# A change to a kernel

A Trainium2 kernel in Tile. Each change is traced through the code before it is run; then its result is given, and at the end why.

## The inputs

From the reference program:

~~~python
D_MODEL = 1024
BATCH = 1
SEQ = 512
DEPTH = 1
EPS = 1e-6
A_GROUPS = 8
A_GROUP_DIM = D_MODEL // A_GROUPS
A_WIDTH = A_GROUPS * A_GROUP_DIM
CHUNK = 128
B_HEADS = 8
B_HEAD_DIM = D_MODEL // 16
B_V_DIM = 2 * B_HEAD_DIM
QK_WIDTH = B_HEADS * 2 * B_HEAD_DIM
B_WIDTH = B_HEADS * B_V_DIM
Q_BLOCK = 128
IN_COLS = 2 * A_WIDTH + 2 * QK_WIDTH + B_WIDTH
N_GROUPS = 4
EXPERTS_PER_GROUP = 8
N_EXPERTS = N_GROUPS * EXPERTS_PER_GROUP
TOP_K = 2
D_EXPERT = D_MODEL // 4
MOE_BLOCK = 128
CHUNK_2 = 64
SB_BLOCK = 128
DN_HEADS = 4
DN_DK = 128
DN_DV = 128
DN_CONV = 4
SB_HEADS = 8
SB_DH = 64
DN_WIDTH = DN_HEADS * DN_DV
SB_WIDTH = SB_HEADS * SB_DH
N_BRANCH = 2
A_QKV1 = 2 * DN_HEADS * DN_DK + DN_WIDTH
A_Z1 = A_QKV1 + DN_WIDTH
A_B1 = A_Z1 + DN_HEADS
A_A1 = A_B1 + DN_HEADS
B_QKV1 = A_A1 + 3 * SB_WIDTH
B_Z1 = B_QKV1 + SB_WIDTH
G1 = B_Z1 + N_BRANCH * D_MODEL
PROJ_WIDTH = G1
_drawn_inputs = setup_inputs
def setup_inputs(seed=0):
    out = dict(first_inputs(seed))
    for name, value in second_inputs(seed + 1).items():
        if name != "x":
            out[name + "_2"] = value
    return out
def setup_inputs(seed=0):
    import zlib
    import numpy as np
    out = dict(_drawn_inputs(seed))
    spreads = {}
    factors = {'v_norm_g': 3.841,
     'b_s': 3.051,
     'q_norm_g': 4.395,
     'k_norm_g': 2.943,
     'lambda_k1': 5.281,
     'lambda_q2': 5.657,
     'sub_norm_g': 4.047,
     'b_gate': 3.865,
     'b_rg': 6.009,
     'b_re': 4.889,
     'norm_gain_2': 5.877,
     'b_gate_2': 8.0,
     'dn_out_gain_2': 8.0,
     'sb_q_gain_2': 8.0,
     'sb_k_gain_2': 8.0}
    for name, (base, spread) in spreads.items():
        noise = np.random.default_rng([zlib.crc32(name.encode()), seed]).standard_normal(out[name].shape)
        drawn = base * np.exp(spread * noise) if base else spread * noise
        out[name] = __import__('jax').numpy.asarray(drawn.astype(out[name].dtype))
    for name, factor in factors.items():
        out[name] = (out[name] * factor).astype(out[name].dtype)
    return out
~~~

## The kernel

This version passes the check below. Parts that the changes do not touch are left out, as marked.

~~~python
import math
from contextlib import ExitStack, nullcontext
import concourse.bass as bass
import concourse.tile as tile
from concourse import mybir
from concourse._compat import with_exitstack
from concourse.masks import make_identity
F = mybir.dt.float32
R = mybir.dt.float32r
I32 = mybir.dt.int32
BF = mybir.dt.bfloat16
AF = mybir.ActivationFunctionType
OP = mybir.AluOpType
AX = mybir.AxisListType
PSUM = bass.MemoryType.PSUM
P = 128
EPS = 1e-6
NEG = -1.0e30
class Ctx:
    pass
def rsqrt_newton(K, out, src, scale, n, tag):
    nc = K.nc
    v = K.sm.tile([P, n], F, name=f"rv_{tag}", tag=f"rv{tag}")
    y = K.sm.tile([P, n], F, name=f"ry_{tag}", tag=f"ry{tag}")
    t = K.sm.tile([P, n], F, name=f"rt_{tag}", tag=f"rt{tag}")
    nc.vector.tensor_scalar(v, src, scale, EPS, op0=OP.mult, op1=OP.add)
    ti = t.bitcast(I32)
    nc.vector.tensor_scalar(ti, v.bitcast(I32), 1, None, op0=OP.logical_shift_right)
    nc.vector.tensor_scalar(y.bitcast(I32), ti, -1.0, float(0x5F3759DF), op0=OP.mult, op1=OP.add)
    for it in range(3):
        nc.vector.scalar_tensor_tensor(t, y, -0.5, y, op0=OP.mult, op1=OP.mult)
        nc.vector.tensor_mul(t, t, v)
        dst = out if it == 2 else y
        nc.vector.scalar_tensor_tensor(dst, t, 1.5, y, op0=OP.add, op1=OP.mult)
def split_scaled(K, H, L, src, gain):
    K.nc.scalar.activation(H, src, AF.Copy, scale=gain)
    K.nc.vector.scalar_tensor_tensor(L, src, gain, H.bitcast(F), op0=OP.mult, op1=OP.subtract)
def split_plain(K, H, L, src):
    K.nc.scalar.copy(H, src)
    K.nc.vector.tensor_sub(L, src, H.bitcast(F))
# ... lines 41 to 43 left out
        raw = K.wp.tile([P, 4, width], F, name=f"raw_{name}_{q}", tag="raw", bufs=K.nraw)
# ... lines 45 to 47 left out
def dense(K, xs, W, n0, nk, evac, name, stationary="x", width=512):
    nc = K.nc
    raws = load_w(K, W, n0, width, nk, name)
    acc = [K.psd.tile([P, 512], F, name=f"acc_{name}_{t}", tag="acc") for t in range(4)]
    for k in range(0, nk, 2):
        wH = K.wp.tile([P, 2, width], R, name=f"wH_{name}_{k}", tag="wH", bufs=K.nwh)
        wL = K.wp.tile([P, 2, width], R, name=f"wL_{name}_{k}", tag="wL", bufs=K.nwh)
        split_plain(K, wH, wL, raws[k // 4][:, k % 4:k % 4 + 2])
        for kk in range(2):
            d = k + kk
            H, L = xs(d)
            for t in range(4):
                ts = slice(t * P, t * P + P)
                s, e = d == 0, d == nk - 1
                if stationary == "x":
                    nc.tensor.matmul(acc[t][:, :width], H[:, ts], wH[:, kk], start=s, stop=False)
                    nc.tensor.matmul(acc[t][:, :width], H[:, ts], wL[:, kk], start=False, stop=False)
                    nc.tensor.matmul(acc[t][:, :width], L[:, ts], wH[:, kk], start=False, stop=e)
                else:
                    nc.tensor.matmul(acc[t], wH[:, kk, ts], H, start=s, stop=False)
                    nc.tensor.matmul(acc[t], wH[:, kk, ts], L, start=False, stop=False)
                    nc.tensor.matmul(acc[t], wL[:, kk, ts], H, start=False, stop=e)
    for t in range(4):
        evac(t, acc[t])
def transpose_x(K, x, rcol, gcol, hs, name):
    nc = K.nc
    src = [K.t8.tile([P, 4, 512], F, name=f"xn_{name}{n}", tag="t8") for n in range(2)]
# ... lines 75 to 77 left out
    for d in range(8):
        ps = K.psb.tile([P, 512], F, name=f"psT_{name}_{d}", tag="b", bufs=3)
        for t in range(4):
            nc.tensor.transpose(ps[:, t * P:t * P + P], src[d // 4][:, t, (d % 4) * P:(d % 4) * P + P], K.ident)
        H, L = hs(d)
        split_scaled(K, H, L, ps, gcol[:, d:d + 1])
def row_rms(K, src, out, name):
    nc = K.nc
    ss = K.sm.tile([P, 4, 2], F, name=f"ss_{name}", tag="ss")
    for t in range(4):
        for half in range(2):
            junk = K.sp.tile([P, 512], F, name=f"junk_{name}_{half}_{t}", tag="junk", bufs=2)
# ... lines 90 to 103 left out
        K.c_off[key] = (cols, off)
        off += n
    ps = K.psb.tile([P, P], F, name=f"ps_cc{name}", tag="b", bufs=3)
    nc.tensor.transpose(ps, rows, K.ident)
    nc.vector.tensor_copy(cols, ps)
def consts_early(K, I):
    K.ident = K.cp.tile([P, P], F, name="ident")
    make_identity(K.nc, K.ident)
    K.c_off = {}
# ... lines 113 to 115 left out
    K.cc = colf
# ... lines 117 to 129 left out
def first_attention(K, I, hs, filler):
# ... lines 131 to 133 left out
    for j, nm in enumerate(("lambda_q1", "lambda_k1", "lambda_q2", "lambda_k2")):
# ... lines 135 to 138 left out
    nc.vector.tensor_reduce(ls, lp, axis=AX.X, op=OP.add)
# ... lines 140 to 144 left out
    base = K.cp.tile([P, 512], F, name="alibi")
    nc.vector.tensor_copy(base, base_i)
    nc.gpsimd.affine_select(out=base, in_=base, pattern=[[-1, 512]], base=384, channel_multiplier=1,
                            compare_op=OP.is_ge, fill=NEG)
    K.o_tok = []
    def load_half(hh):
        tok = {}
        ssq = {}
        for nm, n0 in (("q", 2048), ("k", 3072)):
            T = K.t8.tile([P, 4, 512], F, name=f"{nm}tok{hh}", tag="t8")
            ss = K.sm.tile([P, 4, 8], F, name=f"ss{nm}{hh}")
            def ev(t, acc, T=T, ss=ss, nm=nm):
                nc.scalar.copy(T[:, t], acc)
                junk = K.sp.tile([P, 512], F, name=f"jk{nm}{hh}{t}", tag="junk", bufs=2)
# ... lines 159 to 161 left out
            r = K.sm.tile([P, 32], F, name=f"r{nm}{hh}")
            rsqrt_newton(K, r, ss.rearrange("p a b -> p (a b)"), 1.0 / 64, 32, f"{nm}{hh}")
            for t in range(4):
                v = T[:, t].rearrange("p (g d) -> p g d", d=64)
                nc.vector.tensor_mul(v, v, r[:, 8 * t:8 * t + 8].unsqueeze(2).to_broadcast((P, 8, 64)))
            tok[nm] = T
        V = K.t8.tile([P, 4, 512], F, name=f"vtok{hh}", tag="t8")
        def evv(t, acc):
            if t % 2:
                nc.scalar.copy(V[:, t], acc)
            else:
# ... lines 173 to 179 stand in the diff
        for i, (src, g) in enumerate(((Q, "gq"), (Kt, "gk"))):
            ps = K.psb.tile([P, 512], F, name=f"psqk{h}_{i}", tag="b", bufs=3)
            for t in range(4):
                nc.tensor.transpose(ps[:, t * P:t * P + P], src[:, t, cs], K.ident)
            split_scaled(K, qk[:, 2 * i], qk[:, 2 * i + 1], ps, K.cc(g))
        bias = K.sp.tile([P, 512], F, name=f"bias{h}", tag="bias", bufs=2)
        nc.vector.tensor_scalar_mul(bias, base, 2.0 ** -(h + 1))
        s = K.sp.tile([P, 2, 1280], F, name=f"s{h}", tag="s", bufs=2)
        mx = K.sm.tile([P, 4, 2], F, name=f"mx{h}", tag="mx", bufs=2)
        sums = K.sm.tile([P, 2, 4], F, name=f"sums{h}", tag="sums", bufs=2)
        offs = [0, 128, 384, 768]
        for b in range(4):
            Ln = P * (b + 1)
            for c in range(2):
                rs = slice(64 * c, 64 * c + 64)
# ... lines 195 to 197 left out
                nc.tensor.matmul(ps[:, :Ln], qk[rs, 0, bs], qk[rs, 3, :Ln], start=False, stop=False)
                nc.tensor.matmul(ps[:, :Ln], qk[rs, 1, bs], qk[rs, 2, :Ln], start=False, stop=True)
                nc.vector.tensor_tensor_reduce(
                    out=s[:, c, offs[b]:offs[b] + Ln], in0=ps[:, :Ln], in1=bias[:, 512 - Ln:],
                    op0=OP.add, op1=OP.max, scale=1.0, scalar=-3.0e38, accum_out=mx[:, b, c:c + 1])
        nc.vector.tensor_scalar_mul(mx, mx, -1.0)
        for b in range(4):
            for c in range(2):
                sl = s[:, c, offs[b]:offs[b] + P * (b + 1)]
                nc.scalar.activation(sl, sl, AF.Exp, bias=mx[:, b, c:c + 1], accum_out=sums[:, c, b:b + 1])
        rec = K.sm.tile([P, 2, 4], F, name=f"rec{h}", tag="rec", bufs=2)
# ... lines 209 to 214 stand in the diff
            nc.vector.scalar_tensor_tensor(s[:, 0, sl], s[:, 1, sl], coef[:, b:b + 1], s[:, 0, sl],
                                           op0=OP.mult, op1=OP.add)
            pst = K.psb.tile([P, 4, P], F, name=f"psaT{h}_{b}", tag="b", bufs=3)
            for kb in range(b + 1):
                nc.tensor.transpose(pst[:, kb], s[:, 0, offs[b] + kb * P:offs[b] + kb * P + P], K.ident)
            aT = K.sp.tile([P, 4, P], F, name=f"aT{h}_{b}", tag="aT", bufs=2)
            if b % 2:
                nc.scalar.copy(aT[:, :b + 1], pst[:, :b + 1])
            else:
                nc.vector.tensor_copy(aT[:, :b + 1], pst[:, :b + 1])
            for kb in range(b + 1):
                nc.tensor.matmul(pso[:, b], aT[:, kb], V[:, kb, cs], start=(kb == 0), stop=(kb == b))
        nc.vector.tensor_mul(O[:, :, cs], pso, rec[:, 0].unsqueeze(2).to_broadcast((P, 4, P)))
    def finish(hh, O):
        ss = K.sm.tile([P, 4, 4], F, name=f"sso{hh}")
        for t in range(4):
            junk = K.sp.tile([P, 512], F, name=f"jo{hh}{t}", tag="jo", bufs=1)
# ... lines 232 to 238 left out
    def yb_half(hh, O):
        H = K.t8.tile([P, 4, 512], R, name=f"ybH{hh}", tag="t8")
        L = K.t8.tile([P, 4, 512], R, name=f"ybL{hh}", tag="t8")
        for j in range(4):
            ps = K.psb.tile([P, 512], F, name=f"psyb{hh}{j}", tag="b", bufs=3)
            for t in range(4):
                nc.tensor.transpose(ps[:, t * P:t * P + P], O[:, t, j * P:j * P + P], K.ident)
            split_scaled(K, H[:, j], L[:, j], ps, K.cc("gsub"))
        return H, L
    halves = []
    tok = load_half(0)
    for hh in range(2):
        p0 = K.tc.cur_priority
        if hh == 0:
            nxt = load_half(1)
        else:
            nxt = filler()
# ... lines 256 to 263 stand in the diff
    return halves, nxt
def gate_values(K, I, hs):
    nc = K.nc
    Vs = []
    for n in range(2):
        V = K.t8.tile([P, 4, 512], F, name=f"va{n}", tag="t8")
        ss = K.sm.tile([P, 4, 4], F, name=f"ssva{n}")
        def ev(t, acc):
            nc.scalar.copy(V[:, t], acc)
            junk = K.sp.tile([P, 512], F, name=f"jva{n}{t}", tag="junk", bufs=2)
            nc.scalar.activation(junk, acc, AF.Square)
            nc.vector.tensor_reduce(ss[:, t], junk.rearrange("p (g d) -> p g d", d=P), axis=AX.X, op=OP.add)
        dense(K, hs, I["w_in"][0], 1024 + 512 * n, 8, ev, f"va{n}")
        r = K.sm.tile([P, 16], F, name=f"rva{n}")
        rsqrt_newton(K, r, ss.rearrange("p a b -> p (a b)"), 1.0 / P, 16, f"va{n}")
        for t in range(4):
            v = V[:, t].rearrange("p (g d) -> p g d", d=P)
            nc.vector.tensor_mul(v, v, bcast3(r[:, 4 * t:4 * t + 4], P))
        Vs.append(V)
    return Vs
# ... lines 284 to 291 stand in the diff
        for g in range(4):
            nc.tensor.transpose(ps[:, g], wb[:, 0, 4 * q + g], K.ident)
        nc.scalar.copy(wsT[:, 4 * q:4 * q + 4], ps)
    nc.gpsimd.affine_select(out=wsT, in_=wsT, pattern=[[0, 8], [1, P]], base=0, channel_multiplier=-1,
                            compare_op=OP.is_ge, fill=0.0)
    ya = []
    for n in range(2):
        z = K.sp.tile([P, 4, 512], F, name=f"z{n}", tag="s", bufs=2)
        for gg in range(4):
# ... lines 301 to 307 left out
        H = K.t8.tile([P, 4, 512], R, name=f"yaH{n}", tag="t8")
        L = K.t8.tile([P, 4, 512], R, name=f"yaL{n}", tag="t8")
# ... lines 310 to 333 left out
def split_merged(K, ms, bkey):
    out = []
    for n in range(2):
        H = K.t8.tile([P, 4, 512], R, name=f"mH_{bkey}{n}", tag="t8")
        L = K.t8.tile([P, 4, 512], R, name=f"mL_{bkey}{n}", tag="t8")
# ... lines 339 to 344 left out
def first_block(K, I, dbg):
    nc = K.nc
    xs = []
    xr = I["x"][0].rearrange("(t p) d -> p t d", p=P)
    for half in range(2):
        t = K.t8.tile([P, 4, 512], F, name=f"x{half}", tag="t8")
# ... lines 351 to 357 left out
    for half in range(2):
        h.append((K.t8.tile([P, 4, 512], R, name=f"hH{half}", tag="t8"),
                  K.t8.tile([P, 4, 512], R, name=f"hL{half}", tag="t8")))
    hs = sel(h)
# ... lines 362 to 368 left out
        for br, (ys, Wu) in enumerate(((ya, "w_up_a"), (yb, "w_up_b"))):
# ... lines 370 to 374 left out
def out_and_logits(K, I, m, xr):
# ... lines 376 to 378 left out
    nc.scalar.dma_start(wr[:, :, 4:36], I["w_re"][0].rearrange("(c p) n -> p c n", p=P))
    nc.vector.tensor_mul(wr, wr, bcast3(K.cc("g2", 0, 8), 36))
    K.br = K.cp.tile([P, 36], F, name="br")
    nc.scalar.dma_start(K.br[:, 0:4], I["b_rg"].to_broadcast((P, 4)))
    nc.scalar.dma_start(K.br[:, 4:36], I["b_re"].to_broadcast((P, 32)))
    K.g2b = K.t8r.tile([P, 1024], F, name="g2b", tag="t8r")
    nc.scalar.dma_start(K.g2b, I["norm2_g"].to_broadcast((P, 1024)))
    K.h2d = K.dp.tile([512, 1024], F, name="x1d")
    K.ss2 = K.sm.tile([P, 4, 2], F, name="ss_n2")
# ... lines 388 to 394 stand in the diff
            dense(K, sel(m), I["w_out"][0], 512 * n, 8, ev, f"o1{n}")
        xT = K.t8.tile([P, 4, 512], F, name=f"x1T{n}", tag="t8")
        for d in range(4):
            ps = K.psb.tile([P, 512], F, name=f"psx1T{n}{d}", tag="b", bufs=3)
            for t in range(4):
                nc.tensor.transpose(ps[:, t * P:t * P + P], xo[:, t, d * P:d * P + P], K.ident)
            if d % 2:
                nc.scalar.copy(xT[:, d], ps)
            else:
                nc.vector.tensor_copy(xT[:, d], ps)
        for t in range(4):
            junk = K.sp.tile([P, 512], F, name=f"jn2{n}{t}", tag="jo", bufs=1)
# ... lines 407 to 416 left out
        K.lgh = lgh
# ... lines 418 to 420 left out
def router(K):
# ... lines 422 to 440 left out
    V = nc.vector
# ... lines 442 to 451 left out
        V.tensor_reduce(mx, src, axis=AX.X, op=OP.max)
        V.tensor_tensor(oh, src, bc(mx.unsqueeze(2), (4, n)), op=OP.is_equal)
        V.tensor_mul(oh, oh, bc(jf[:, :n].unsqueeze(1), (4, n)))
        fi = tmp(4)
        V.tensor_reduce(fi, oh, axis=AX.X, op=OP.min)
        V.tensor_tensor(oh, oh, bc(fi.unsqueeze(2), (4, n)), op=OP.is_equal)
# ... lines 458 to 463 left out
    V.tensor_reduce(gate, eg, axis=AX.X, op=OP.add)
# ... lines 465 to 473 left out
    V.scalar_tensor_tensor(le8b, oh1, NEG, le8, op0=OP.mult, op1=OP.add)
# ... lines 475 to 481 left out
    K.cw = K.cp.tile([P, 2, 4], F, name="cw")
# ... lines 483 to 497 left out
    nc.gpsimd.affine_select(out=U[:, 0], in_=U[:, 0], pattern=[[1, P]], base=0, channel_multiplier=-1,
                            compare_op=OP.is_gt, fill=0.0)
# ... lines 500 to 505 left out
    K.mxi = K.cp.tile([P, 1], I32, name="mxi")
    V.tensor_copy(K.mxi, mxc)
    K.posm = K.cp.tile([P, 4, 32], F, name="posm")
# ... lines 509 to 516 left out
    K.mh = K.cp.tile([P, 2], F, name="mh")
    V.tensor_scalar(K.mh[:, 0:1], pf, 64.0, None, op0=OP.is_lt)
    V.tensor_scalar(K.mh[:, 1:2], pf, 64.0, None, op0=OP.is_ge)
    K.Cb = K.cp.tile([P, 4, 16, 7], BF, name="Cb")
# ... lines 521 to 530 left out
    K.slot = K.cp.tile([P, P], F, name="slot")
# ... lines 532 to 534 left out
    K.gi = K.cp.tile([P, 16], I32, name="gi")
    K.ti = K.cp.tile([P, 16], I32, name="ti")
    K.rs = K.cp.tile([P, 16], F, name="rslot")
# ... lines 538 to 550 left out
    V = K.nc.vector
# ... lines 552 to 561 left out
def moe_weights(K, I, e, dyn=False):
# ... lines 563 to 566 left out
        nm = "d"
# ... lines 568 to 570 left out
        nm = str(e)
    w13 = []
    for q in range(2):
        t = K.t8.tile([P, 4, 512], F, name=f"w13_{nm}_{q}", tag="t8")
# ... lines 575 to 579 left out
        w2 = K.wp.tile([P, 2, 1024], F, name=f"w2_{nm}", tag="raw", bufs=K.nraw)
    else:
        w2 = K.t8.tile([P, 2, 1024], F, name=f"w2_{nm}", tag="t8")
# ... lines 583 to 585 left out
    K.nc.gpsimd.indirect_dma_start(out=G, out_offset=None, in_=K.h2d[:, :],
                                   in_offset=bass.IndirectOffsetOnAxis(ap=idx, axis=0),
                                   bounds_check=511, oob_is_err=False)
def scatter_rows(K, Y, idx):
    K.nc.gpsimd.indirect_dma_start(out=K.yd[:, :], out_offset=bass.IndirectOffsetOnAxis(ap=idx, axis=0),
                                   in_=Y, in_offset=None, bounds_check=1023, oob_is_err=False)
def pack_rows(K, G, rs, nm):
    nc = K.nc
    nc.vector.scalar_tensor_tensor(G, G, rs, K.g2b, op0=OP.mult, op1=OP.mult)
    S = K.sp.tile([P, 8, 2, 2, 64], R, name=f"S{nm}", tag="s", bufs=2)
    for q in range(2):
        ps = K.psb.tile([P, 4, 2, 64], F, name=f"psG{nm}{q}", tag="b", bufs=3)
# ... lines 598 to 603 left out
def expert_in(K, S, js, w13, nm):
    nc = K.nc
    acc = [K.psd.tile([P, 512], F, name=f"acc_e{nm}{j}", tag="acc") for j in js]
    for k in range(0, 8, 2):
        wH = K.wp.tile([P, 2, 512], R, name=f"ewH{nm}_{k}", tag="wH", bufs=K.nwh)
        wL = K.wp.tile([P, 2, 512], R, name=f"ewL{nm}_{k}", tag="wL", bufs=K.nwh)
        split_plain(K, wH, wL, w13[k // 4][:, k % 4:k % 4 + 2])
        for kk in range(2):
            d = k + kk
            for a, j in zip(acc, js):
                st = S[:, d, j].rearrange("p a b -> p (a b)")
# ... lines 615 to 617 left out
    for a, j in zip(acc, js):
        pre = K.sp.tile([P, 512], F, name=f"pre{nm}{j}", tag="bias", bufs=2)
# ... lines 620 to 623 left out
        th = K.sp.tile([P, 2, 64], F, name=f"th{nm}{j}", tag="th", bufs=2)
# ... lines 625 to 635 left out
def moe(K, I, x1):
# ... lines 637 to 639 left out
    K.yd = K.dp.tile([1024, 1024], F, name="yd")
    K.JJ = K.cp.tile([P, 64], F, name="JJ")
# ... lines 642 to 648 left out
    def out_tiles(nm):
        po = [K.psd.tile([P, 512], F, name=f"po{nm}_{n}", tag="acc") for n in range(2)]
        Y = K.sp.tile([P, 1024], F, name=f"Y{nm}", tag="aT", bufs=2)
        return po, Y
    for k in range(16):
        G = G2[:, k % 2]
        gather_rows(K, G, K.gi[:, k:k + 1])
        S = pack_rows(K, G, K.rs[:, k:k + 1], str(k))
        po, Y = None, None
# ... lines 658 to 663 left out
        po, Y = out_tiles(str(k))
# ... lines 665 to 668 left out
    for n in range(2):
        xo = K.t8.tile([P, 4, 512], F, name=f"x2_{n}", tag="t8")
# ... lines 671 to 675 left out
        y = K.t8.tile([P, 2, 1024], F, name=f"yl{t}", tag="t8")
# ... lines 677 to 682 left out
def overflow(K, I, G, out_tiles, finish):
# ... lines 684 to 691 left out
    with tc.If(rv > 64):
        roff = K.cp.tile([P, 1], F, name="roff")
        nc.vector.memset(roff, -64.0)
        with tc.For_i(0, 4) as r:
            with tc.For_i(0, 32) as e:
# ... lines 697 to 699 left out
                C = K.sp.tile([P, 4, 7], BF, name="ovC", tag="ovC", bufs=1)
# ... lines 701 to 714 left out
                rs = K.sm.tile([P, 1], F, name="ovrs")
                slot_index(K, sb, gi, ti, rs, 1, "ov")
                gather_rows(K, G, gi)
                S = pack_rows(K, G, rs, "ov")
                w13, w2 = moe_weights(K, I, e, dyn=True)
                hid = expert_in(K, S, [0, 1], w13, "ov")
                po, Y = out_tiles("ov")
# ... lines 722 to 725 left out
def consts2(K):
    nc = K.nc
    c = K.cp
    K.ones = c.tile([P, P], F, name="ones")
    nc.gpsimd.memset(K.ones, 1.0)
    K.uinc = c.tile([P, P], F, name="uinc")
    nc.gpsimd.affine_select(out=K.uinc, in_=K.ones, pattern=[[1, P]], base=0, channel_multiplier=-1,
                            compare_op=OP.is_ge, fill=0.0)
    up = K.sp.tile([P, P], F, name="upper", tag="junk", bufs=2)
    nc.vector.tensor_sub(up, K.uinc, K.ident)
    K.lmask = c.tile([P, 8, P], F, name="lmask")
# ... lines 737 to 742 left out
    for lb in range(7):
        nc.vector.scalar_tensor_tensor(K.lmask[:, lb], xf, float(2 ** lb), up, op0=OP.is_ge, op1=OP.mult)
    for lb in range(6):
        nc.vector.tensor_sub(K.lmask[:, lb], K.lmask[:, lb], K.lmask[:, lb + 1])
    ps = K.psb.tile([P, P], F, name="ps_m1", tag="b", bufs=3)
    nc.tensor.transpose(ps, K.lmask[:, 0], K.ident)
    nc.vector.tensor_copy(K.lmask[:, 7], ps)
    K.ntri = c.tile([P, 2, P], R, name="ntri")
# ... lines 751 to 754 left out
def bcast3(a, n):
    return a.unsqueeze(2).to_broadcast((P, a.shape[1], n))
def delta_inputs(K, I, hs, W):
    nc = K.nc
    tok = {}
    ss = K.sm.tile([P, 2, 4, 4], F, name="ssqk")
    for ti, nm in enumerate(("k", "q", "v")):
# ... lines 762 to 764 left out
        T = K.t8.tile([P, 4, 512], F, name=f"tok2{nm}", tag="t8")
        def ev(h, acc, nm=nm, U=U, T=T, col0=col0, ti=ti):
            j0 = col0 // P + h
            y = K.sp.tile([P, 512], F, name=f"cv{nm}{h}", tag="cv", bufs=2)
            th = K.sp.tile([P, 512], F, name=f"cth{nm}{h}", tag="cth", bufs=2)
# ... lines 770 to 786 left out
        tok[nm] = T
# ... lines 788 to 792 left out
def delta_gates(K, I, BA):
# ... lines 794 to 805 left out
    nc.scalar.activation(l, l, AF.Exp, scale=-1.0)
    nc.scalar.activation(l, l, AF.Ln, bias=1.0)
# ... lines 808 to 811 left out
    ps = K.psb.tile([P, 2, 16], F, name="psgc", tag="b", bufs=3)
    nc.tensor.matmul(ps[:, 0], K.uinc, gf, start=True, stop=True)
    nc.tensor.matmul(ps[:, 1], K.ones, gf, start=True, stop=True)
    gc = K.sm.tile([P, 2, 16], F, name="gc")
    nc.vector.tensor_copy(gc, ps)
    ex = K.sm.tile([P, 3, 16], F, name="gex")
    nc.vector.tensor_copy(ex[:, 0:2], gc)
    nc.vector.tensor_sub(ex[:, 2], gc[:, 1], gc[:, 0])
    nc.scalar.activation(ex, ex, AF.Exp)
# ... lines 821 to 827 stand in the diff
    def v4(a):
        return a[:, t].rearrange("p (h d) -> p h d", d=P)
    kn, qn, vn = v4(tok["k"]), v4(tok["q"]), v4(tok["v"])
    nc.vector.tensor_mul(kn, kn, bcast3(r[:, 0, s4], P))
    nc.vector.tensor_mul(qn, qn, bcast3(r[:, 1, s4], P))
    nc.vector.tensor_mul(vn, vn, bcast3(beta[:, s4], P))
    kT = K.sp.tile([P, 4, P], F, name=f"kT{t}", tag="kT", bufs=2)
    for src, dst in ((kn, kT), (qn, qT[:, t])):
        ps = K.psb.tile([P, 4, P], F, name=f"pskT{t}", tag="b", bufs=3)
# ... lines 837 to 839 left out
    kbe = K.sp.tile([P, 4, P], F, name=f"kbe{t}", tag="kbe", bufs=2)
# ... lines 841 to 844 left out
    DL = K.sp.tile([P, 4, P], F, name=f"DL{t}", tag="cv", bufs=2)
    DU = K.sp.tile([P, 4, P], F, name=f"DU{t}", tag="cth", bufs=2)
# ... lines 847 to 849 left out
    nc.scalar.activation(DL, DL, AF.Exp, scale=-1.0)
    nc.scalar.activation(DU, DU, AF.Exp)
    nc.gpsimd.affine_select(out=DL, in_=DL, pattern=[[0, 4], [-1, P]], base=0, channel_multiplier=1,
                            compare_op=OP.is_gt, fill=0.0)
    nc.gpsimd.affine_select(out=DU, in_=DU, pattern=[[0, 4], [1, P]], base=0, channel_multiplier=-1,
                            compare_op=OP.is_ge, fill=0.0)
# ... lines 856 to 861 left out
    W5 = K.sp.tile([P, 5, 4, P], F, name=f"W5{t}", tag="s", bufs=2)
    MT, T, Tt, C, X = (W5[:, i] for i in range(5))
    for h in range(4):
        nc.scalar.activation(X[:, h], pk[:, h], AF.Copy, scale=beta[:, 4 * t + h:4 * t + h + 1])
    nc.vector.tensor_mul(X, X, DL)
    nc.vector.tensor_mul(kqT[:, t], pq, DU)
    pm = K.psb.tile([P, 4, P], F, name=f"psMT{t}", tag="b", bufs=3)
    for h in range(4):
        nc.tensor.transpose(pm[:, h], X[:, h], K.ident)
    nc.scalar.copy(MT, pm)
    def mb(i):
        return K.lmask[:, i:i + 1].to_broadcast((P, 4, P))
    idb = K.ident.unsqueeze(1).to_broadcast((P, 4, P))
    nc.vector.tensor_mul(T, X, mb(7))
# ... lines 876 to 896 stand in the diff
    nc.scalar.copy(vn, pu)
    pw = K.psb.tile([P, 4, P], F, name=f"psw{t}", tag="b", bufs=3)
# ... lines 899 to 905 stand in the diff
    S = None
    for t in range(4):
        u = tok["v"][:, t].rearrange("p (h d) -> p h d", d=P)
        kd = tok["k"][:, t].rearrange("p (h d) -> p h d", d=P)
        Ot = O[:, t].rearrange("p (h d) -> p h d", d=P)
        if t:
            pw = K.psb.tile([P, 4, P], F, name=f"psws{t}", tag="b", bufs=3)
            for h in range(4):
                nc.tensor.matmul(pw[:, h], wT[:, t, h], S[:, h], start=True, stop=True)
            nc.vector.tensor_sub(u, u, pw)
            pq = K.psb.tile([P, 4, P], F, name=f"psqs{t}", tag="b", bufs=3)
            for h in range(4):
                nc.tensor.matmul(pq[:, h], qT[:, t, h], S[:, h], start=True, stop=True)
            for h in range(4):
                nc.scalar.activation(Ot[:, h], pq[:, h], AF.Copy, scale=ex[:, 0, 4 * t + h:4 * t + h + 1])
        po = K.psb.tile([P, 4, P], F, name=f"pso2{t}", tag="b", bufs=3)
        for h in range(4):
            nc.tensor.matmul(po[:, h], kqT[:, t, h], u[:, h], start=True, stop=True)
        if t:
            nc.vector.tensor_add(Ot, Ot, po)
        else:
            nc.scalar.copy(Ot, po)
        if t < 3:
            pS = K.psb.tile([P, 4, P], F, name=f"psS{t}", tag="b", bufs=3)
            for h in range(4):
                nc.tensor.matmul(pS[:, h], kd[:, h], u[:, h], start=True, stop=True)
            Sn = K.sp.tile([P, 4, P], F, name=f"S2{t}", tag="kT", bufs=2)
            if t:
                for h in range(4):
                    nc.vector.scalar_tensor_tensor(Sn[:, h], S[:, h], ex[:, 1, 4 * t + h:4 * t + h + 1], pS[:, h],
                                                   op0=OP.mult, op1=OP.add)
            else:
                nc.vector.tensor_copy(Sn, pS)
# ... lines 939 to 945 stand in the diff
        ps = K.psb.tile([P, 512], F, name=f"psqkb{c2}_{i}", tag="b", bufs=3)
# ... lines 947 to 1002 stand in the diff
    r3 = K.sm.tile([P, 4], F, name="r3")
    row_rms(K, x2, r3, "n3")
    for n in range(2):
        nc.sync.dma_start(x2d.rearrange("(t p) d -> p t d", p=P)[:, :, 512 * n:512 * n + 512], x2[n])
    h = []
    for half in range(2):
        h.append((K.t8.tile([P, 4, 512], R, name=f"h3H{half}", tag="t8"),
                  K.t8.tile([P, 4, 512], R, name=f"h3L{half}", tag="t8")))
    hs = sel(h)
    transpose_x(K, x2, r3, K.cc("g3", 0, 8), hs, "h3")
    tok, r = delta_inputs(K, I, hs, W)
# ... lines 1014 to 1016 left out
    def sq(i, t, src):
        junk = K.sp.tile([P, 512], F, name=f"jb{i}{t}", tag="junk", bufs=2)
        nc.scalar.activation(junk, src, AF.Square)
        nc.vector.tensor_reduce(ssb[:, i, t], junk.rearrange("p (g d) -> p g d", d=64), axis=AX.X, op=OP.add)
    Q = K.t8.tile([P, 4, 512], F, name="qbtok", tag="t8")
    def evA(t, acc):
        nc.vector.tensor_copy(BA[:, t], acc[:, 0:8])
        nc.scalar.copy(Q[:, t, 0:252], acc[:, 8:260])
    def evB(t, acc):
        nc.scalar.copy(Q[:, t, 252:512], acc[:, 0:260])
        sq(0, t, Q[:, t])
# ... lines 1028 to 1036 stand in the diff
        sq(1, t, acc)
    dense(K, hs, W, 2568, 8, evK, "kb")
    V = K.t8.tile([P, 4, 512], F, name="vbtok", tag="t8")
    dense(K, hs, W, 3080, 8, lambda t, acc: nc.scalar.copy(V[:, t], acc), "vb")
    rb = K.sm.tile([P, 2, 32], F, name="rb2")
    rsqrt_newton(K, rb.rearrange("p a b -> p (a b)"), ssb.rearrange("p a t h -> p (a t h)"), 1.0 / 64, 64, "b2")
    for i, T in enumerate((Q, Kt)):
# ... lines 1044 to 1061 stand in the diff
            if t % 2:
                nc.scalar.copy(Z[:, t], acc)
            else:
# ... lines 1065 to 1099 stand in the diff
            nc.vector.tensor_scalar(g[:, t], g[:, t], 0.5, 0.5, op0=OP.mult, op1=OP.add)
    ys = []
    for nm, z in (("oa", za), ("ob", zb)):
        H = K.t8.tile([P, 4, 512], R, name=f"{nm}H", tag="t8")
        L = K.t8.tile([P, 4, 512], R, name=f"{nm}L", tag="t8")
        for t in range(0, 4, 2):
            split_plain(K, H[:, t:t + 2], L[:, t:t + 2], z[:, t:t + 2])
        ys.append((H, L))
    ms = []
    for n in range(2):
        m = K.sp.tile([P, 4, 512], F, name=f"m2{n}", tag="s", bufs=2)
        for br in range(2):
            if (n, br) not in gates:
                gates[n, br] = gate_unit(K, hs, W, 4104, "bg2", n, br, K.t8, "t8")
            up_unit(K, sel([ys[br]]), I[("w_up_a_2", "w_up_b_2")[br]][0], 4, gates[n, br], m, "bg2", n, br)
        ms.append(m)
    m = split_merged(K, ms, "bg2")
# ... lines 1117 to 1123 stand in the diff
        out.append(xo)
    return out
@with_exitstack
def body(ctx: ExitStack, tc, I, O, dbg=None):
    K = Ctx()
    K.tc, K.nc = tc, tc.nc
    nc = tc.nc
    K.nraw, K.nwh = 2, 2
    K.act_mark = None
    K.cp = ctx.enter_context(tc.tile_pool(name="cp", bufs=1))
    K.wp = ctx.enter_context(tc.tile_pool(name="wp", bufs=2))
    K.t8 = ctx.enter_context(tc.tile_pool(name="t8", bufs=12))
    K.t8r = ctx.enter_context(tc.tile_pool(name="t8r", bufs=2))
    K.psd = ctx.enter_context(tc.tile_pool(name="psd", bufs=4, space=PSUM))
    K.psb = ctx.enter_context(tc.tile_pool(name="psb", bufs=3, space=PSUM))
    K.dp = ctx.enter_context(tc.tile_pool(name="dp", bufs=1, space=bass.MemoryType.DRAM))
    def tok(ap):
        return ap.rearrange("(t p) d -> p t d", p=P)
    def load(name):
        xs = []
        for n in range(2):
            xo = K.t8.tile([P, 4, 512], F, name=f"ld{n}", tag="t8")
# ... lines 1146 to 1151 left out
    with ExitStack() as s1:
        K.sm = s1.enter_context(tc.tile_pool(name="sm", bufs=1))
        K.sp = s1.enter_context(tc.tile_pool(name="sp", bufs=2))
# ... lines 1155 to 1166 left out
    K.sm = ctx.enter_context(tc.tile_pool(name="sm2", bufs=1))
    K.sp = ctx.enter_context(tc.tile_pool(name="sp2", bufs=2))
    x2d = K.dp.tile([512, 1024], F, name="x2d")
# ... lines 1170 to 1190 left out
~~~

## The check

Each version is built for the chip and then run in the instruction-level simulator with its race detector on. The run must end, and the outputs must be finite and agree with the reference within bounds. A version can fail by a data race, a semaphore race, a deadlock, NaN or inf, wrong values, a read of memory that it has not written, or a refusal by the build. The simulator fills memory that was never written with NaN and refuses most reads of bytes that still belong to an earlier tile. Tile gives a tile its slot at its first write; tiles of one tag take their slots in the order in which the code first writes them, while other ready work may be reordered; a deadlock over slots is found when the kernel is built.

## Change 1, to the kernel above

~~~diff
--- before.py
+++ after.py
@@ -173,7 +173,7 @@
                 nc.vector.tensor_copy(V[:, t], acc)
         dense(K, hs, w_in, 4096 + 512 * hh, 8, evv, f"v{hh}")
         return tok["q"], tok["k"], V
-    def head(hh, j, Q, Kt, V, O):
+    def scores(hh, j, Q, Kt):
         h = 4 * hh + j
         cs = slice(j * P, j * P + P)
         qk = K.t8r.tile([P, 4, 512], R, name=f"qkT{h}", tag="t8r")
@@ -209,6 +209,9 @@
         nc.vector.reciprocal(rec, sums)
         coef = K.sm.tile([P, 4], F, name=f"coef{h}", tag="coef", bufs=2)
         nc.vector.scalar_tensor_tensor(coef, sums[:, 0], nlam, rec[:, 1], op0=OP.mult, op1=OP.mult)
+        return h, cs, s, rec, coef, offs
+    def mix(st, V, O):
+        h, cs, s, rec, coef, offs = st
         pso = K.psb.tile([P, 4, P], F, name=f"pso{h}", tag="ob", bufs=1)
         for b in range(4):
             sl = slice(offs[b], offs[b] + P * (b + 1))
@@ -256,8 +259,12 @@
         p1 = K.tc.cur_priority
         with K.tc.high_priority(offset=p1 - p0):
             O = K.t8.tile([P, 4, 512], F, name=f"otok{hh}", tag="t8")
+            st = scores(hh, 0, tok[0], tok[1])
             for j in range(4):
-                head(hh, j, *tok, O)
+                cur = st
+                if j < 3:
+                    st = scores(hh, j + 1, tok[0], tok[1])
+                mix(cur, tok[2], O)
             finish(hh, O)
             halves.append(yb_half(hh, O))
         tok = nxt
@@ -284,8 +291,8 @@
 def gating(K, I, hs, Vs):
     nc = K.nc
     wb = K.t8r.tile([P, 2, 8, P], F, name="wsbs", tag="t8r")
-    nc.sync.dma_start(wb[:, 0], I["w_s"][0].rearrange("g t s -> t g s"))
-    nc.sync.dma_start(wb[:, 1], I["b_s"].to_broadcast((P, 8, P)))
+    nc.gpsimd.dma_start(wb[:, 0], I["w_s"][0].rearrange("g t s -> t g s"))
+    nc.gpsimd.dma_start(wb[:, 1], I["b_s"].to_broadcast((P, 8, P)))
     wsT = K.t8r.tile([P, 8, P], F, name="wsT", tag="t8r")
     for q in range(2):
         ps = K.psb.tile([P, 4, P], F, name=f"pswsT{q}", tag="b", bufs=3)
@@ -388,7 +395,7 @@
     x1, K.lgh = [], []
     for n in range(2):
         xo = K.t8.tile([P, 4, 512], F, name=f"x1_{n}", tag="t8")
-        nc.sync.dma_start(xo, xr[:, :, 512 * n:512 * n + 512])
+        nc.gpsimd.dma_start(xo, xr[:, :, 512 * n:512 * n + 512])
         if m is not None:
             def ev(t, acc):
                 nc.vector.tensor_add(xo[:, t], acc, xo[:, t])
@@ -821,7 +828,7 @@
     be = K.sm.tile([P, 16], F, name="bexp")
     nc.vector.tensor_mul(be, beta.rearrange("p t h -> p (t h)"), ex[:, 0])
     return beta.rearrange("p t h -> p (t h)"), g, gc, ex, be
-def delta_chunk(K, t, tok, r, dg, qT, wT, kqT):
+def delta_prep(K, t, tok, r, dg, qT, kqT):
     nc = K.nc
     beta, g, gc, ex, be = dg
     s4 = slice(4 * t, 4 * t + 4)
@@ -876,21 +883,29 @@
     nc.vector.tensor_sub(T, idb, T)
     nc.vector.tensor_mul(Tt, MT, mb(0))
     nc.vector.tensor_sub(Tt, idb, Tt)
-    for lb in range(1, 7):
-        nc.vector.tensor_mul(C, MT, mb(lb))
-        px = K.psb.tile([P, 4, P], F, name=f"psX{t}_{lb}", tag="b", bufs=3)
+    return dict(t=t, W5=W5, kn=kn, vn=vn, kbe=kbe, ekd=ex[:, 2, s4])
+def delta_level(K, st, lb):
+    nc = K.nc
+    t = st["t"]
+    MT, T, Tt, C, X = (st["W5"][:, i] for i in range(5))
+    nc.vector.tensor_mul(C, MT, K.lmask[:, lb:lb + 1].to_broadcast((P, 4, P)))
+    px = K.psb.tile([P, 4, P], F, name=f"psX{t}_{lb}", tag="b", bufs=3)
+    for h in range(4):
+        nc.tensor.matmul(px[:, h], C[:, h], T[:, h], start=True, stop=True)
+    nc.scalar.copy(X, px)
+    p1 = K.psb.tile([P, 4, P], F, name=f"psTt{t}_{lb}", tag="b", bufs=3)
+    for h in range(4):
+        nc.tensor.matmul(p1[:, h], X[:, h], Tt[:, h], start=True, stop=True)
+    if lb < 6:
+        p2 = K.psb.tile([P, 4, P], F, name=f"psT{t}_{lb}", tag="b", bufs=3)
         for h in range(4):
-            nc.tensor.matmul(px[:, h], C[:, h], T[:, h], start=True, stop=True)
-        nc.scalar.copy(X, px)
-        p1 = K.psb.tile([P, 4, P], F, name=f"psTt{t}_{lb}", tag="b", bufs=3)
-        for h in range(4):
-            nc.tensor.matmul(p1[:, h], X[:, h], Tt[:, h], start=True, stop=True)
-        if lb < 6:
-            p2 = K.psb.tile([P, 4, P], F, name=f"psT{t}_{lb}", tag="b", bufs=3)
-            for h in range(4):
-                nc.tensor.matmul(p2[:, h], Tt[:, h], X[:, h], start=True, stop=True)
-            nc.vector.tensor_sub(T, T, p2)
-        nc.vector.tensor_sub(Tt, Tt, p1)
+            nc.tensor.matmul(p2[:, h], Tt[:, h], X[:, h], start=True, stop=True)
+        nc.vector.tensor_sub(T, T, p2)
+    nc.vector.tensor_sub(Tt, Tt, p1)
+def delta_apply(K, st, wT):
+    nc = K.nc
+    t = st["t"]
+    Tt, vn, kbe = st["W5"][:, 2], st["vn"], st["kbe"]
     pu = K.psb.tile([P, 4, P], F, name=f"psu{t}", tag="b", bufs=3)
     for h in range(4):
         nc.tensor.matmul(pu[:, h], Tt[:, h], vn[:, h], start=True, stop=True)
@@ -899,7 +914,7 @@
     for h in range(4):
         nc.tensor.matmul(pw[:, h], kbe[:, h], Tt[:, h], start=True, stop=True)
     nc.scalar.copy(wT[:, t], pw)
-    nc.vector.tensor_mul(kn, kn, bcast3(ex[:, 2, s4], P))
+    nc.vector.tensor_mul(st["kn"], st["kn"], bcast3(st["ekd"], P))
 def delta_scan(K, tok, dg, qT, wT, kqT, O):
     nc = K.nc
     ex = dg[3]
@@ -939,7 +954,8 @@
             S = Sn
 def after(K):
     return K.tc.issue_after(K.act_mark.ins) if K.act_mark is not None else nullcontext()
-def stick_head_pair(K, c2, Q, Kt, V):
+OFFS = [0, 512, 896, 1152]
+def stick_qk(K, c2, Q, Kt):
     nc = K.nc
     qk = K.t8r.tile([P, 4, 512], R, name=f"qkbT{c2}", tag="t8r")
     for i, (src, gk) in enumerate(((Q, "gsq"), (Kt, "gsk"))):
@@ -947,56 +963,74 @@
         for t in range(4):
             nc.tensor.transpose(ps[:, t * P:t * P + P], src[:, t, c2 * P:c2 * P + P], K.ident)
         split_scaled(K, qk[:, 2 * i], qk[:, 2 * i + 1], ps, K.cc(gk))
-    po = K.psb.tile([P, 512], F, name=f"psob{c2}", tag="ob", bufs=1)
-    offs = [0, 512, 896, 1152]
-    for hh in range(2):
-        h = 2 * c2 + hh
-        rs = slice(64 * hh, 64 * hh + 64)
-        HL = K.sp.tile([P, 2, 1280], R, name=f"spHL{h}", tag="s", bufs=2)
-        LS = K.sp.tile([P, 1280], F, name=f"LS{h}", tag="kbe", bufs=2)
-        for kb in range(4):
-            n = 512 - P * kb
-            o = slice(offs[kb], offs[kb] + n)
-            ks, qs = slice(kb * P, kb * P + P), slice(kb * P, 512)
-            pz = K.psb.tile([P, 512], F, name=f"psz{h}_{kb}", tag="b", bufs=3)
-            z = pz[:, :n]
-            nc.tensor.matmul(z, qk[rs, 2, ks], qk[rs, 0, qs], start=True, stop=False)
-            nc.tensor.matmul(z, qk[rs, 2, ks], qk[rs, 1, qs], start=False, stop=False)
-            nc.tensor.matmul(z, qk[rs, 3, ks], qk[rs, 0, qs], start=False, stop=True)
-            l = K.sp.tile([P, 512], F, name=f"l{h}_{kb}", tag="cv", bufs=2)[:, :n]
-            sp = K.sp.tile([P, 512], F, name=f"sp{h}_{kb}", tag="cth", bufs=2)[:, :n]
-            ab = nc.scalar.activation(l, z, AF.Abs)
-            if h == 0 and kb == 0:
-                with K.tc.issue_after(ab.ins):
-                    K.act_mark = nc.scalar.preload_act_table_set("natural_log_exp_and_others")
-            with after(K):
-                nc.scalar.activation(l, l, AF.Exp, scale=-1.0)
-            nc.scalar.activation(l, l, AF.Ln, bias=1.0)
-            nc.vector.scalar_tensor_tensor(sp, z, 0.0, l, op0=OP.max, op1=OP.add)
-            nc.vector.scalar_tensor_tensor(LS[:, o], z, 0.0, l, op0=OP.min, op1=OP.subtract)
-            nc.gpsimd.affine_select(out=sp[:, :P], in_=sp[:, :P], pattern=[[1, P]], base=0, channel_multiplier=-1,
-                                    compare_op=OP.is_gt, fill=0.0)
-            split_plain(K, HL[:, 0, o], HL[:, 1, o], sp)
-        for kb in range(4):
-            n = 512 - P * kb
-            o = slice(offs[kb], offs[kb] + n)
-            pr = K.psb.tile([P, 512], F, name=f"psr{h}_{kb}", tag="b", bufs=3)
+    return qk
+def stick_keep(K, h, qk):
+    nc = K.nc
+    hh = h % 2
+    rs = slice(64 * hh, 64 * hh + 64)
+    HL = K.sp.tile([P, 2, 1280], R, name=f"spHL{h}", tag="s", bufs=2)
+    LS = K.sp.tile([P, 1280], F, name=f"LS{h}", tag="kbe", bufs=2)
+    for kb in range(4):
+        n = 512 - P * kb
+        o = slice(OFFS[kb], OFFS[kb] + n)
+        ks, qs = slice(kb * P, kb * P + P), slice(kb * P, 512)
+        pz = K.psb.tile([P, 512], F, name=f"psz{h}_{kb}", tag="b", bufs=3)
+        z = pz[:, :n]
+        nc.tensor.matmul(z, qk[rs, 2, ks], qk[rs, 0, qs], start=True, stop=False)
+        nc.tensor.matmul(z, qk[rs, 2, ks], qk[rs, 1, qs], start=False, stop=False)
+        nc.tensor.matmul(z, qk[rs, 3, ks], qk[rs, 0, qs], start=False, stop=True)
+        l = K.sp.tile([P, 512], F, name=f"l{h}_{kb}", tag="cv", bufs=2)[:, :n]
+        sp = K.sp.tile([P, 512], F, name=f"sp{h}_{kb}", tag="cth", bufs=2)[:, :n]
+        ab = nc.scalar.activation(l, z, AF.Abs)
+        if h == 0 and kb == 0:
+            with K.tc.issue_after(ab.ins):
+                K.act_mark = nc.scalar.preload_act_table_set("natural_log_exp_and_others")
+        with after(K):
+            nc.scalar.activation(l, l, AF.Exp, scale=-1.0)
+        nc.scalar.activation(l, l, AF.Ln, bias=1.0)
+        nc.vector.scalar_tensor_tensor(sp, z, 0.0, l, op0=OP.max, op1=OP.add)
+        nc.vector.scalar_tensor_tensor(LS[:, o], z, 0.0, l, op0=OP.min, op1=OP.subtract)
+        nc.gpsimd.affine_select(out=sp[:, :P], in_=sp[:, :P], pattern=[[1, P]], base=0, channel_multiplier=-1,
+                                compare_op=OP.is_gt, fill=0.0)
+        split_plain(K, HL[:, 0, o], HL[:, 1, o], sp)
+    return HL, LS
+def stick_mix(K, h, st, po, V):
+    nc = K.nc
+    HL, LS = st
+    hh = h % 2
+    for kb in range(4):
+        n = 512 - P * kb
+        o = slice(OFFS[kb], OFFS[kb] + n)
+        pr = K.psb.tile([P, 512], F, name=f"psr{h}_{kb}", tag="b", bufs=3)
+        for i in range(2):
+            nc.tensor.matmul(pr[:, :n], K.ntri[:, 0], HL[:, i, o], start=(i == 0), stop=(i == 1 and kb == 3))
+        for k2 in range(kb + 1, 4):
+            n2 = 512 - P * k2
             for i in range(2):
-                nc.tensor.matmul(pr[:, :n], K.ntri[:, 0], HL[:, i, o], start=(i == 0), stop=(i == 1 and kb == 3))
-            for k2 in range(kb + 1, 4):
-                n2 = 512 - P * k2
-                for i in range(2):
-                    nc.tensor.matmul(pr[:, n - n2:n], K.ntri[:, 1], HL[:, i, offs[k2]:offs[k2] + n2],
-                                     start=False, stop=(k2 == 3 and i == 1))
-            nc.vector.tensor_add(LS[:, o], LS[:, o], pr[:, :n])
-            last = nc.scalar.activation(LS[:, o], LS[:, o], AF.Exp)
-            dg = LS[:, offs[kb]:offs[kb] + P]
-            nc.gpsimd.affine_select(out=dg, in_=dg, pattern=[[1, P]], base=0, channel_multiplier=-1,
-                                    compare_op=OP.is_gt, fill=0.0)
-            nc.tensor.matmul(po[64 * hh:64 * hh + 64, P * kb:512], V[:, kb, h * 64:h * 64 + 64], LS[:, o],
-                             start=(kb == 0), stop=(kb == 3), tile_position=(0, 64 * hh))
-    K.act_last = last
-    return po
+                nc.tensor.matmul(pr[:, n - n2:n], K.ntri[:, 1], HL[:, i, OFFS[k2]:OFFS[k2] + n2],
+                                 start=False, stop=(k2 == 3 and i == 1))
+        nc.vector.tensor_add(LS[:, o], LS[:, o], pr[:, :n])
+        K.act_last = nc.scalar.activation(LS[:, o], LS[:, o], AF.Exp)
+        dg = LS[:, OFFS[kb]:OFFS[kb] + P]
+        nc.gpsimd.affine_select(out=dg, in_=dg, pattern=[[1, P]], base=0, channel_multiplier=-1,
+                                compare_op=OP.is_gt, fill=0.0)
+        nc.tensor.matmul(po[64 * hh:64 * hh + 64, P * kb:512], V[:, kb, h * 64:h * 64 + 64], LS[:, o],
+                         start=(kb == 0), stop=(kb == 3), tile_position=(0, 64 * hh))
+def stick(K, Q, Kt, V, ob):
+    qks = {0: stick_qk(K, 0, Q, Kt)}
+    st = stick_keep(K, 0, qks[0])
+    for h in range(8):
+        cur = st
+        if h < 7:
+            c = (h + 1) // 2
+            if c not in qks:
+                qks[c] = stick_qk(K, c, Q, Kt)
+            st = stick_keep(K, h + 1, qks[c])
+        if h % 2 == 0:
+            po = K.psb.tile([P, 512], F, name=f"psob{h}", tag="ob", bufs=1)
+        stick_mix(K, h, cur, po, V)
+        if h % 2:
+            K.nc.scalar.copy(ob[:, h // 2], po)
 def second_block(K, I, x2, x2d):
     nc = K.nc
     W = I["w_in_2"][0]
@@ -1028,9 +1062,9 @@
     dense(K, hs, W, 2048, 8, evA, "qbA", width=260)
     dg = delta_gates(K, I, BA)
     dense(K, hs, W, 2308, 8, evB, "qbB", width=260)
-    qT, wT, kqT = (K.t8.tile([P, 4, 4, P], F, name=nm, tag="t8") for nm in ("qT2", "wT2", "kqT2"))
-    for t in range(4):
-        delta_chunk(K, t, tok, r, dg, qT, wT, kqT)
+    qT = K.t8.tile([P, 4, 4, P], F, name="qT2", tag="t8")
+    wT, kqT = (K.t8r.tile([P, 4, 4, P], F, name=nm, tag="t8r") for nm in ("wT2", "kqT2"))
+    p0 = K.tc.cur_priority
     Kt = K.t8.tile([P, 4, 512], F, name="kbtok", tag="t8")
     def evK(t, acc):
         nc.scalar.copy(Kt[:, t], acc)
@@ -1044,18 +1078,6 @@
         for t in range(4):
             v = T[:, t].rearrange("p (g d) -> p g d", d=64)
             nc.vector.tensor_mul(v, v, bcast3(rb[:, i, 8 * t:8 * t + 8], 64))
-    O = tok["q"]
-    delta_scan(K, tok, dg, qT, wT, kqT, O)
-    sso = K.sm.tile([P, 16], F, name="sso2")
-    for t in range(4):
-        junk = K.sp.tile([P, 512], F, name=f"jo2{t}", tag="junk", bufs=2)
-        nc.scalar.activation(junk, O[:, t], AF.Square)
-        nc.vector.tensor_reduce(sso[:, 4 * t:4 * t + 4], junk.rearrange("p (g d) -> p g d", d=P), axis=AX.X, op=OP.add)
-    ro = K.sm.tile([P, 16], F, name="ro2")
-    rsqrt_newton(K, ro, sso, 1.0 / P, 16, "o2")
-    for t in range(4):
-        v = O[:, t].rearrange("p (g d) -> p g d", d=P)
-        nc.vector.tensor_mul(v, v, bcast3(ro[:, 4 * t:4 * t + 4], P))
     def raw_unit(n0, nm):
         Z = K.t8.tile([P, 4, 512], F, name=nm, tag="t8")
         def ev(t, acc):
@@ -1065,35 +1087,56 @@
                 nc.vector.tensor_copy(Z[:, t], acc)
         dense(K, hs, W, n0, 8, ev, nm, stationary="w")
         return Z
-    oT = K.t8.tile([P, 4, 512], F, name="oT", tag="t8")
-    for hd in range(4):
-        ps = K.psb.tile([P, 512], F, name=f"psoa{hd}", tag="b", bufs=3)
+    za = K.t8.tile([P, 4, 512], F, name="za", tag="t8")
+    def evz(t, acc):
+        th = K.sp.tile([P, 512], F, name=f"tha{t}", tag="junk", bufs=2)
+        nc.scalar.activation(th, acc, AF.Tanh, scale=0.5)
+        nc.vector.scalar_tensor_tensor(za[:, t], th, 1.0, acc, op0=OP.add, op1=OP.mult)
+    dense(K, hs, W, 1536, 8, evz, "za", stationary="w")
+    p1 = K.tc.cur_priority
+    with K.tc.high_priority(offset=p1 - p0):
+        for t in range(0, 4, 2):
+            a = [delta_prep(K, u, tok, r, dg, qT, kqT) for u in (t, t + 1)]
+            for lb in range(1, 7):
+                for st in a:
+                    delta_level(K, st, lb)
+            for st in a:
+                delta_apply(K, st, wT)
+        O = tok["q"]
+        delta_scan(K, tok, dg, qT, wT, kqT, O)
+        sso = K.sm.tile([P, 16], F, name="sso2")
         for t in range(4):
-            nc.tensor.transpose(ps[:, t * P:t * P + P], O[:, t, hd * P:hd * P + P], K.ident)
-        nc.scalar.activation(oT[:, hd], ps, AF.Copy, scale=K.cc("gdn"))
+            junk = K.sp.tile([P, 512], F, name=f"jo2{t}", tag="kT", bufs=2)
+            nc.scalar.activation(junk, O[:, t], AF.Square)
+            nc.vector.tensor_reduce(sso[:, 4 * t:4 * t + 4], junk.rearrange("p (g d) -> p g d", d=P), axis=AX.X, op=OP.add)
+        ro = K.sm.tile([P, 16], F, name="ro2")
+        rsqrt_newton(K, ro, sso, 1.0 / P, 16, "o2")
+        for t in range(4):
+            v = O[:, t].rearrange("p (g d) -> p g d", d=P)
+            nc.vector.tensor_mul(v, v, bcast3(ro[:, 4 * t:4 * t + 4], P))
+        for hd in range(4):
+            ps = K.psb.tile([P, 512], F, name=f"psoa{hd}", tag="b", bufs=3)
+            for t in range(4):
+                nc.tensor.transpose(ps[:, t * P:t * P + P], O[:, t, hd * P:hd * P + P], K.ident)
+            nc.vector.scalar_tensor_tensor(za[:, hd], ps, K.cc("gdn"), za[:, hd], op0=OP.mult, op1=OP.mult)
     p0 = K.tc.cur_priority
-    za = raw_unit(1536, "za")
     zb = raw_unit(3592, "zb")
-    gates = {(0, br): raw_unit(4104 + 1024 * br, f"gr{br}") for br in range(1)}
+    gates = {(0, br): raw_unit(4104 + 1024 * br, f"gr{br}") for br in range(2)}
     p1 = K.tc.cur_priority
     with K.tc.high_priority(offset=p1 - p0):
         ob = K.t8.tile([P, 4, 512], F, name="ob", tag="t8")
-        for c2 in range(4):
-            nc.scalar.copy(ob[:, c2], stick_head_pair(K, c2, Q, Kt, V))
+        stick(K, Q, Kt, V, ob)
     K.act_mark = K.act_last
     def silu2(z, t):
         th = K.sp.tile([P, 512], F, name=f"thz{t}", tag="junk", bufs=2)
         with after(K):
             nc.scalar.activation(th, z[:, t], AF.Tanh, scale=0.5)
         nc.vector.scalar_tensor_tensor(z[:, t], th, 1.0, z[:, t], op0=OP.add, op1=OP.mult)
-    for hd in range(4):
-        silu2(za, hd)
-        nc.vector.tensor_mul(za[:, hd], oT[:, hd], za[:, hd])
     for c2 in range(4):
         silu2(zb, c2)
         nc.vector.scalar_tensor_tensor(zb[:, c2], ob[:, c2], 0.5, zb[:, c2], op0=OP.mult, op1=OP.mult)
-    for g in (gates[0, 0],):
-        br = 0
+    for br in range(2):
+        g = gates[0, br]
         for t in range(4):
             with after(K):
                 nc.scalar.activation(g[:, t], g[:, t], AF.Tanh, bias=K.cc("bg2", 8 * br + t), scale=0.5)
@@ -1117,7 +1160,7 @@
     out = []
     for n in range(2):
         xo = K.t8.tile([P, 4, 512], F, name=f"xo{n}", tag="t8")
-        nc.sync.dma_start(xo, x2d.rearrange("(t p) d -> p t d", p=P)[:, :, 512 * n:512 * n + 512])
+        nc.gpsimd.dma_start(xo, x2d.rearrange("(t p) d -> p t d", p=P)[:, :, 512 * n:512 * n + 512])
         def ev(t, acc):
             nc.vector.tensor_add(xo[:, t], acc, xo[:, t])
         dense(K, sel(m), I["w_out_2"][0], 512 * n, 8, ev, f"o2{n}")
~~~

### Trace

1. The hunks in order:
- `head` splits into `scores` and `mix` (tags "t8r", "bias", "s", "mx", "sums", "rec", "coef", then "ob", "b", "aT").
- The attention loop runs `scores(j+1)` before `mix(j)`.
- `gating` loads `wb` from the gpsimd queue; so does `xo` in `out_and_logits`.
- `delta_chunk` becomes `delta_prep`, `delta_level` and `delta_apply`, sharing a dict ("s", "kbe", "kT", "cv", "cth", "b").
- `stick_head_pair` becomes `stick_qk`, `stick_keep`, `stick_mix` and `stick` ("t8r", "s", "kbe", "cv", "cth", "ob", "b").
- In `second_block`, `wT` and `kqT` move to "t8r". The za dense moves up with its SiLU fused. The delta work moves under high priority, `jo2` goes to "kT", `oT` disappears, and two gates are prefetched.
- The final `xo` loads from `x2d` move to gpsimd.

2. First attention, slots.
- The order is scores0, scores1, mix0, scores2, mix1, scores3, mix2, mix3. `s` has tag "s", bufs=2.
- At scores2, s0 must be free. Its last reader is the transpose in mix0, which precedes scores2 in code. s3 likewise needs mix1, which precedes it.
- `rec` and `coef` have bufs=2 and live from scores to mix, with the same distance of two.
- `mx`, `sums`, `bias` and `qk` end inside scores. Of the tiles made in `scores`, the printed body of `mix` reads only `s`, `rec` and `coef`.
- `pso` has one "ob" bank, first written inside mix and released by `tensor_mul(O...)` before the next mix. Closed.

3. Does the last trip read a missing state? At j=3, `cur = st` holds scores3 and no new scores is made. For hh=1, `st = scores(hh, 0, ...)` is made afresh. `filler()` is traced before the scores of hh=1, so any "s" or "t8r" tile in it comes wholly earlier in tag order and needs nothing from them. No cycle.

4. DMA queues.
- The source and destination of `wb` are both F, so no cast is involved. The repeated source of `b_s` is a broadcast read, which the Trainium skill's page on DMA allows. The destination dims after the partition are steps within the row.
- `x2d` is written by `nc.sync.dma_start(x2d...)` and read by gpsimd. The same page says that for a DMA that reads what an earlier DMA wrote, the queue is no substitute for a wait on the first one's completion semaphore. `x2d` is a tile of `K.dp`, so its write and read are tracked and a wait is made across queues. Closed.

5. Delta pair, buffers for t=0,1.
- prep0 and prep1 write W5_0 and W5_1 (tag "s", 10240 bytes each, bufs=2), and both live until apply. `kbe` 0 and 1 do the same (bufs=2).
- prep2 comes after apply0 and apply1, whose last reads are `Tt` and `kbe` in `pw`. Both slots of each tag are then freed.
- `kT` is one tile per prep and is read in that prep. `DL` and `DU` end at `tensor_mul(X, X, DL)` and the `kqT` product. Two slots suffice, with no third live tile.

6. Are the level data the same?
- Old loop: C = MT·mask(lb), px = CᵀT, X = px, p1 = XᵀTt, p2 = TtᵀX, T -= p2, Tt -= p1. `delta_level` has the same order with the W5 indices 0..4 = MT, T, Tt, C, X.
- lb runs 1..6, and p2 is skipped at 6. `delta_apply` takes index 2, which is Tt.
- `kn` is scaled by `ex[:, 2, s4]` only in apply, as `ekd`. `vn` is overwritten by `pu` after being its moving operand.
- Chunk u touches `tok[..][:, u]`, so the pair is disjoint.
- PSUM "b": each level uses px, p1 and p2, three banks. px is released by `scalar.copy(X, px)`, p2 and p1 by the two subtractions. The next chunk's px waits only on earlier work. Closed.

7. t8 slots (12), counted by first write in code order.
- h3 takes 4, tok2 k/q/v 3 and `qbtok` 1, making 8. Then kbtok is 9, vbtok 10, za 11. `qT`, although its tile() call is earlier, is first written in prep0 and is 12. Everything fits.
- Suspicion: the high-priority delta work needs qT while low-priority Kt, V and za come first in tag order. Those need only `hs`, the weight tags, acc, "junk" and small tiles, and none needs delta results. This costs delay, not a cycle.
- Old order had a thirteenth tile, vbtok, before the scan. The scan itself takes no t8 tile, so it could run ahead and release slots. The count is consistent with the passing code.

8. The next t8 tiles are zb, gr0, gr1, ob. After the delta section tok k, tok v and qT are released, and `O` = tok q is released by the psoa transposes. Live are h 4, Q, Kt, V, za = 8; four more make exactly 12. `ob` is first written after gr1, so the high-priority copy of `po` can stall. The gr1 dense uses acc and weights only, never "ob" or "b", so it completes and the stall ends.

9. Later t8 use. After stick, Q, Kt and V are free, and `ob` is free after the zb products. h 4, za, zb, gr0 and gr1 = 8, plus oaH, oaL, obH, obL = 12. za and zb free after the splits. Both (0, br) keys are in `gates`, so no gate_unit runs for n=0.

10. t8r (2 slots): kqT is first written in prep, wT in apply, each 4·4·128·4 = 8192 bytes, like the qk tiles. Both are last read in `delta_scan`. qkbT0 comes after that in code. qkbT2 is first written at h=3, when keep0 and keep1 (readers of qkbT0) have been traced. Hidden t8r users before this cannot be judged, but g2b's printed readers (`pack_rows`) belong to the MoE.

11. `jo2` in "kT": Sn0, Sn1, Sn2 precede it. S and Sn are two live tiles at most, and the t=3 reads of Sn2 precede the first `junk`. Size 2048 bytes, as the other kT tiles. Closed.

12. Fused za.
- Old: oT = ps·gdn, z = (tanh(z/2)+1)·z, product. New: the same factors, with acc in place of the stored z.
- The layout with stationary "w" puts channel block t in `acc[t]`, and hd indexes the same blocks.
- `scalar_tensor_tensor(za[:, t], th, 1.0, acc)` has one PSUM tensor. The other has `ps` as its only PSUM input, and `K.cc("gdn")` is a pointer scalar. VectorE reads acc after `th` exists, so the ScalarE and VectorE reads of that bank are ordered.

13. Activation tables: the new Tanh could land near the explicit preload. The Trainium skill's ScalarE page says that a back-end pass puts a load before every activation that needs one, so only time is at stake. `K.act_last` ends as the Exp of h=7, kb=3, traced before every edge that uses it.

14. Stick loop.
- Order: keep0, keep1, po, mix0, qk1, keep2, mix1, copy, keep3, po, mix2, ... keep7, mix6, mix7, copy. HL ("s") and LS ("kbe") reach distance two, and mix0 precedes keep2. c=(h+1)//2 gives 1,1,2,2,3,3 for h=1..6, matching head h+1.
- po: mix0 writes partitions 0-63 and mix1 writes 64-127. `start` at kb=0 covers all 512 columns. The skill's PSUM page puts a clear on the written quadrants only, so the mix1 start leaves partitions 0-63 alone. The matmuls of keep2 go to "b" banks.
- `LS[:, o]` is written in keep before the add in mix.

15. Second gate: columns 4104+1024·br and bias `8 * br + t` for br=1 give 5128 and 8..11. PROJ_WIDTH is 6152, so the bounds hold and the columns are the first half of branch 1.

16. Weighing: no fault follows from any step. The riskiest access is the first write of `ob` at exactly twelve t8 slots. It is closed by the psoa loop line reading `O` for the last time before zb, gr0, gr1 and ob in tag order. The remaining doubt lies in hidden t8 and t8r users. The forecast is that the kernel builds, ends and agrees.

Verdict before the run: it passes the check (chance of passing: 86 in 100).

### Result

The version passed the check.

## Why change 1 passed

A near version deadlocked:

~~~text
DeadlockException: Deadlock detected!
Tile psob2_9945 (needed by I-9958, InstMatmult from kernel.py::1017) is waiting for a slot of tag 'ob' of pool 'psb' (bufs=1); all of that tag's slots are held by psob0_9732.
Tile ob_9599 (needed by I-9886, InstTensorCopy from kernel.py::1033) is waiting for a slot of tag 't8' of pool 't8' (bufs=12); all of that tag's slots are held by gr0_9349, gr1_9474, h3H0_6988, h3H1_6990, h3L0_6989, h3L1_6991, kbtok_7939, oT_9199, qbtok_7644, vbtok_8076, za_8225, zb_9224.
Tile LS4_10002 (needed by I-10013, InstTensorScalarPtr from kernel.py::992) is waiting for a slot of tag 'kbe' of pool 'sp2' (bufs=2); all of that tag's slots are held by LS2_9789, LS3_9888.
[cut]
~~~

From that version to this one:

~~~diff
--- before.py
+++ after.py
@@ -1088,5 +1088,10 @@
         dense(K, hs, W, n0, 8, ev, nm, stationary="w")
         return Z
-    za = raw_unit(1536, "za")
+    za = K.t8.tile([P, 4, 512], F, name="za", tag="t8")
+    def evz(t, acc):
+        th = K.sp.tile([P, 512], F, name=f"tha{t}", tag="junk", bufs=2)
+        nc.scalar.activation(th, acc, AF.Tanh, scale=0.5)
+        nc.vector.scalar_tensor_tensor(za[:, t], th, 1.0, acc, op0=OP.add, op1=OP.mult)
+    dense(K, hs, W, 1536, 8, evz, "za", stationary="w")
     p1 = K.tc.cur_priority
     with K.tc.high_priority(offset=p1 - p0):
@@ -1110,10 +1115,9 @@
             v = O[:, t].rearrange("p (g d) -> p g d", d=P)
             nc.vector.tensor_mul(v, v, bcast3(ro[:, 4 * t:4 * t + 4], P))
-        oT = K.t8.tile([P, 4, 512], F, name="oT", tag="t8")
         for hd in range(4):
             ps = K.psb.tile([P, 512], F, name=f"psoa{hd}", tag="b", bufs=3)
             for t in range(4):
                 nc.tensor.transpose(ps[:, t * P:t * P + P], O[:, t, hd * P:hd * P + P], K.ident)
-            nc.scalar.activation(oT[:, hd], ps, AF.Copy, scale=K.cc("gdn"))
+            nc.vector.scalar_tensor_tensor(za[:, hd], ps, K.cc("gdn"), za[:, hd], op0=OP.mult, op1=OP.mult)
     p0 = K.tc.cur_priority
     zb = raw_unit(3592, "zb")
@@ -1129,7 +1133,4 @@
             nc.scalar.activation(th, z[:, t], AF.Tanh, scale=0.5)
         nc.vector.scalar_tensor_tensor(z[:, t], th, 1.0, z[:, t], op0=OP.add, op1=OP.mult)
-    for hd in range(4):
-        silu2(za, hd)
-        nc.vector.tensor_mul(za[:, hd], oT[:, hd], za[:, hd])
     for c2 in range(4):
         silu2(zb, c2)
~~~

The likeliest break is the slot for `ob`, the last of the tiles that share tag "t8" (bufs=12) during `stick`. Live then are the four h3 tiles, `Q`, `Kt`, `V`, `za`, `zb`, gr0 and gr1: eleven, so `ob` is the twelfth.

The near version also kept `oT`, and its message lists exactly twelve holders, `oT_9199` and `za_8225` among them, while `ob_9599` waits. Without `ob`, the copy of psob0 cannot run, so psob2 waits for the single "ob" bank. LS4 waits behind LS2 and LS3.

No holder can leave first. `oT` and `za` met only in the loop after `stick`, behind `silu2(za, hd)`, whose Tanh sits under `after(K)` with `K.act_mark = K.act_last`, the final Exp of `stick`. `Q`, `Kt` and `V` serve later heads. `zb` and the gates wait for the same mark, and the h tiles serve later gate units.

Here `evz` applies the SiLU straight from `acc`, and `nc.vector.scalar_tensor_tensor(za[:, hd], ps, K.cc("gdn"), za[:, hd], op0=OP.mult, op1=OP.mult)` folds the product in before `stick`. No `oT` is needed. The rule, a tile waits for a free slot of its tag, comes from the task's text on Tile and from the message.

On a chip. No chip run of this version is shown, and a pass in the simulator leaves that open.

The trace in hindsight. The forecast was right. Step 8 decided it: live "h 4, Q, Kt, V, za = 8; four more make exactly 12". The recount agrees, and the near version's twelve holders are the same eleven tiles plus `oT`, with `ob` left outside.



Step 16 credits the last read of `O`, which does release tok q; the removal of `oT`, noted in step 1 and weighed in step 12 only for its values, is what the near run shows to be decisive, and the trace did not say that a thirteenth tile could never be freed.

The pass settles, for the build and the simulator, the doubt over hidden "t8" and "t8r" users in steps 10 and 16. Steps 2 and 5 rested partly on left-out lines of `scores` and `delta_prep`.

To carry over. When work is prefetched beside a high-priority section that shares its pool tag, count every tile live at that section's last first write, and check whether any holder's release is ordered behind the section's own end, as `after(K)` does here.
